# A change to a kernel

A Trainium2 kernel in raw Bass. Each change is traced through the code before it is run; then its result is given, and at the end why.

## The inputs

From the reference program:

~~~python
D_MODEL = 1024
BATCH = 1
SEQ = 256
DEPTH = 2
HEAD_DIM = 64
A_HEADS = 8
B_HEADS = 4
C_HEADS = 4
A_WIDTH = A_HEADS * HEAD_DIM
B_WIDTH = B_HEADS * HEAD_DIM
C_WIDTH = C_HEADS * HEAD_DIM
MIX_WIDTH = A_WIDTH + B_WIDTH + C_WIDTH
MOBA_BLOCK = 256
MOBA_TOPK = 3
MOBA_QCHUNK = 128
RET_CHUNK = 256
MLSTM_CHUNK = 128
PAD_MULT = 256
CONV_K = 4
RMS_EPS = 1e-6
HEAD_NORM_EPS = 1e-5
ROPE_BASE = 10000.0
SPLIT_SIZES = [A_WIDTH] * 4 + [B_WIDTH] * 4 + [C_WIDTH] * 5 + [C_HEADS, C_HEADS]
N_IN = sum(SPLIT_SIZES)
DEPTH_2 = 1
GRID_W = 64
D_MIX = D_MODEL
N_Q_HEADS = 8
N_KV_HEADS = 2
GQA_GROUP = N_Q_HEADS // N_KV_HEADS
ATTN_W = N_Q_HEADS * HEAD_DIM
KV_W = N_KV_HEADS * HEAD_DIM
LRU_W = D_MIX - ATTN_W
LRU_BLOCKS = 8
LRU_BW = LRU_W // LRU_BLOCKS
LRU_C = 8.0
CONV_W = 4
CONV_PAD_L = 2
ROPE_THETA = 10000.0
ROPE_HALF = HEAD_DIM // 2
Q_BLOCK = 128
N_EXPERTS = 32
TOP_K = 4
D_FF = D_MODEL
SWIGLU_ALPHA = 1.702
SWIGLU_LIMIT = 7.0
MOE_BLOCK = 256
NORM_EPS = 1e-5
def setup_inputs(seed=0):
    out = dict(first_inputs(seed))
    for name, value in second_inputs(seed + 1).items():
        if name != "x":
            out[name + "_2"] = value
    return out
def setup_inputs(seed=0):
    import zlib
    import numpy as np
    out = dict(_drawn_inputs(seed))
    spreads = {}
    factors = {'b_gate_2': 8.0, 'b_up_2': 24.172, 'b_down_2': 8.0}
    for name, (base, spread) in spreads.items():
        noise = np.random.default_rng([zlib.crc32(name.encode()), seed]).standard_normal(out[name].shape)
        drawn = base * np.exp(spread * noise) if base else spread * noise
        out[name] = __import__('jax').numpy.asarray(drawn.astype(out[name].dtype))
    for name, factor in factors.items():
        out[name] = (out[name] * factor).astype(out[name].dtype)
    return out
~~~

## The kernel

This version passes the check below. Parts that the changes do not touch are left out, as marked.

~~~python
from contextlib import ExitStack
import numpy as np
import concourse.bass as bass
from concourse import mybir
F32 = mybir.dt.float32
I32 = mybir.dt.int32
U32 = mybir.dt.uint32
ALU = mybir.AluOpType
ACT = mybir.ActivationFunctionType
AX = mybir.AxisListType.X
P = 128
D = 1024
S = 256
TC = S // P
KC = D // P
HD = 64
DEPTH = 2
A_HEADS, B_HEADS, C_HEADS = 8, 4, 4
LRU = 512
LC = LRU // P
Q_HEADS, KV_HEADS = 8, 2
E = 32
TOPK = 4
T = 32
Q = P // T
QD = D // Q
SLOTS = 6
SLOT = 4096
CAUSAL = 3 * P
LRU_C, SWIGLU_ALPHA, SWIGLU_LIMIT = 8.0, 1.702, 7.0
RMS_EPS, HEAD_EPS, NORM_EPS = 1e-6, 1e-5, 1e-5
SCALE = HD ** -0.5
IN_GROUPS = [(4096, 264), (3072, 512), (0, 512), (512, 512), (3584, 512),
             (1024, 512), (1536, 512), (2048, 512), (2560, 512)]
LAYER_TURNS = 12
IN2_GROUPS = [(768, 512), (512, 256), (0, 512), (1280, 512)]
BLOCK2_TURNS = 6
GATE_UP_LOADS = [(w, h) for h in range(2) for w in ("w_gate_2", "w_up_2")]
DOWN_LOADS = [("w_down_2", h) for h in range(2)]
EXPERT_TURNS = len(GATE_UP_LOADS) + len(DOWN_LOADS)
TR_L, PJ_L, SC_L = 16, 18, 27
ARG_L, RES_L, POW_L = 8, 11, 3
OUT_L = 4
PJ_0, OUT_0 = 5, 2
STEPS_L = 107
A_STEPS = 3
HIDDEN = 2 * (S // T) - 1
RING = 9
RING_EXPERTS = 3
MAX_BLOCKS = 64
TABLE = MAX_BLOCKS + S // T
# ... lines 52 to 56 left out
N_ROWS = DEPTH * N_ROWS1 + 68
N_ROW_LOADS, N_PARAM_LOADS = 3, 9 + 6
def shape_constants():
# ... lines 60 to 94 left out
    t["hid_at"] = np.tile(((np.arange(MAX_BLOCKS) + HIDDEN - 1) % HIDDEN * QD).astype(f), (P, 1))
    t["slot_iota"] = np.tile(np.arange(T, dtype=f), (P, Q))
    t["iota64"] = np.tile(np.arange(TABLE, dtype=f), (P, 1))
    t["filled"] = np.tile(np.concatenate([[-1.0], T * np.arange(1, S // T)]).astype(f), (P, 1))
# ... lines 99 to 104 left out
def build(nc, ins, out):
    consts_at = ins["consts_at"]
    ctx = ExitStack()
    with ctx:
        def sb(name, shape, dt=F32):
            return ctx.enter_context(nc.sbuf_tensor(name, shape, dt))
        def sem(name):
            return ctx.enter_context(nc.semaphore(name))
        ring = sb("ring", [P, SLOTS + 2, SLOT])
        def before(slot, at, shape):
            n = int(np.prod(shape))
            a = ring[:, SLOTS + slot, at:at + n]
            dims = "abc"[:len(shape)]
            return a.rearrange(f"p ({' '.join(dims)}) -> p {' '.join(dims)}", **dict(zip(dims, shape)))
        const = sb("const", [P, ins["consts"].shape[1]])
        def K(name):
            a, n = consts_at[name]
            return const[:, a:a + n]
        ident, ones = K("ident"), K("ones")
        x_mem = sb("x_mem", [P, TC * D + 6 * CAUSAL + 8 * S + C_HEADS * CAUSAL])
# ... lines 125 to 149 left out
        vgB = before(0, 2048, (TC, 512))
        agT = before(0, 0, (4, S))
        eg = before(0, 1024, (4, S))
        eB = before(0, 3072, (TC, 256))
        qkA = mem1[:, :].rearrange("p (c s) -> p c s", c=8)
        rawC = mem2[:, :].rearrange("p (c s) -> p c s", c=4)
        rawB = mem2[:, 0:4 * S].rearrange("p (c s) -> p c s", c=4)
        rotB = mem3[:, 0:4 * S].rearrange("p (c s) -> p c s", c=4)
        qkC = mem3[:, 4 * S:].rearrange("p (c s) -> p c s", c=4)
        wC = mem4[:, :].rearrange("p (h n) -> p h n", h=C_HEADS)
        sB = wC
        prob = mem5[:, 0:4 * CAUSAL].rearrange("p (h n) -> p h n", h=4)
        probT = mem5[:, 4 * CAUSAL:].rearrange("p (h n) -> p h n", h=2)
        rw = mem5[0:C_HEADS, :].rearrange("p (r n) -> p r n", r=9)
        xn_flat = xn[:, :, :].rearrange("p c d -> p (c d)")
        yBC = xn_flat[:, 0:512].rearrange("p (g d) -> p g d", d=HD)
        tmp = xn_flat[:, 512:1024].rearrange("p (g d) -> p g d", d=HD)
        eC = xn_flat[:, 1024:2048].rearrange("p (c n) -> p c n", c=TC)
        def four(a):
            return a.rearrange("p (c s) -> p c s", c=4)
        free_at = consts_at["swap"][0]
        lraw = mem2[:, :].rearrange("p (c s) -> p c s", c=4)
        xc, sq2 = four(mem3[:, 0:4 * S]), four(mem3[:, 4 * S:8 * S])
        flat2 = lambda a: a[:, :, :].rearrange("p c n -> p (c n)")
        gate = [[four(mem1[:, 0:4 * S]), four(mem1[:, 4 * S:8 * S])], [four(flat2(vA)), four(flat2(vgB))]]
        decay2 = [agT, eg]
        gel = four(xn_flat[:, 0:4 * S])
        lru_w = mem5[:, 0:2048].rearrange("p (u n) -> p u n", u=16)
        p2 = mem5[:, 0:2048].rearrange("p (h n) -> p h n", h=4)
        qk = mem4[:, 0:1280].rearrange("p (c h d) -> p c h d", c=TC, h=Q_HEADS + KV_HEADS)
        v2 = vC[:, :, :, :].rearrange("p c h d -> p (c h d)")[:, 0:2 * P].rearrange("p (c n) -> p c n", c=TC)
        rot1 = xn_flat[:, 1024:1664].rearrange("p (h d) -> p h d", d=HD)
        rot2 = mem2[:, 0:640].rearrange("p (h d) -> p h d", d=HD)
        qkT = const[:, free_at:free_at + 5 * S].rearrange("p (c s) -> p c s", c=5)
        pT2 = const[:, free_at + 5 * S:free_at + 9 * S].rearrange("p (j n) -> p j n", j=2)
        ao = four(xn_flat[:, 4 * S:8 * S])
        sqL, sqA = gate[1][1], sq2
        neg2, sum2, half_b = small[:, 80:88], small[:, 88:96], small[:, 192:208]
        def score_banks(pair):
            return PJ[0:2] if pair == 1 else SC
        def lam(i):
            return small[:, 136 + 8 * i:144 + 8 * i]
        top_at = sb("top_at", [P, TC, 8], U32)
        n_blocks, n_first = sb("n_blocks", [P, E], I32), sb("n_first", [P, E], I32)
# ... lines 194 to 196 left out
        def piece(*shape):
            n = int(np.prod(shape))
            a = mem2[:, at[0]:at[0] + n]
            at[0] += n
            return a if len(shape) == 1 else a.rearrange("p (c n) -> p c n", c=shape[0])
# ... lines 202 to 228 left out
        bank = [ctx.enter_context(nc.psum_tensor(f"bank{i}", [P, 512], F32)) for i in range(8)]
        PJ, TR, SC = bank[0:4], bank[4:6], bank[6:8]
        LB = [bank[6], bank[7], bank[4], bank[5]]
        OUT = [bank[2], bank[3], bank[6], bank[7]]
        GB, UB, YB, XGB = bank[0], bank[1], bank[4], bank[5]
        HTB, XTB = YB[:, 0:QD], YB[:, QD:2 * QD]
        x_in, consts_in = [sem(f"x_in{c}") for c in range(TC)], sem("consts_in")
        rows_in = sem("rows_in")
        ident_in = sem("ident_in")
        params_in, roww_in = sem("params_in"), sem("roww_in")
        w_in_slot = [sem(f"w_in_slot{i}") for i in range(SLOTS + 2)]
        expert_in = [sem(f"expert_in{i}") for i in range(RING)]
        half_used, down_used = sem("half_used"), sem("down_used")
        banks_clear = sem("banks_clear")
        load_begun = sem("load_begun")
        x_ready = sem("x_ready")
        xn_ready = sem("xn_ready")
        xw_ready = sem("xw_ready")
        tr_ready, tr_used = sem("tr_ready"), sem("tr_used")
        pj_ready, pj_used = sem("pj_ready"), sem("pj_used")
        sc_ready, sc_used = sem("sc_ready"), sem("sc_used")
        out_ready = sem("out_ready")
        act_arg, act_res = sem("act_arg"), sem("act_res")
        pow_arg, pow_res = sem("pow_arg"), sem("pow_res")
        probs_ready = sem("probs_ready")
        qkC_ready, rotB_ready = sem("qkC_ready"), sem("rotB_ready")
        yC_ready, yB_ready = sem("yC_ready"), sem("yB_ready")
        fills = sem("fills")
        dve_step = sem("dve_step")
        xc_ready, lru_w_in, lru_w_zero = sem("xc_ready"), sem("lru_w_in"), sem("lru_w_zero")
        qk_ready, lru_ready, y2_ready = sem("qk_ready"), sem("lru_ready"), sem("y2_ready")
        bias_in, bdown_in, wr_in = sem("bias_in"), sem("bdown_in"), sem("wr_in")
        mask_ready, gates_ready, count_ready = sem("mask_ready"), sem("gates_ready"), sem("count_ready")
        tables_ready, first_ready = sem("tables_ready"), sem("first_ready")
        out_done = sem("out_done")
        ex = {n: sem("ex_" + n) for n in
              ("sel", "xs", "xs_out", "xt", "xt_out", "g", "uc", "gc", "eg", "h", "ht", "ht_out", "hs", "y", "y_out", "sum", "added",
               "selg", "gt", "gt_out", "bsel", "out")}
        class Steps:
            def __init__(self, eng, s, base=0):
                self.eng, self.s, self.base, self.n = eng, s, base, 0
            def go(self, i):
                i.then_inc(self.s, 1)
                self.n += 1
            def wait(self):
                self.eng.wait_ge(self.s, self.base + self.n)
            def do(self, i):
                self.go(i)
                self.wait()
        param_loads = []
        def param(dst, src):
            param_loads.append((dst, src))
# ... lines 281 to 304 left out
            def load(slot, dst, src):
                sp.dma_start(dst, src).then_inc(w_in_slot[slot], 16)
            def load_cols(slot, w, c0, n):
                load(slot, ring[:, slot, 0:KC * n].rearrange("p (k n) -> p k n", n=n),
                     w[:, c0:c0 + n].rearrange("(k p) n -> p k n", p=P))
            def slot_free(turn, l):
                if turn >= SLOTS:
                    sp.wait_ge(pj_ready, l * PJ_L + (PJ_0 + 2 * (turn - SLOTS + 1)))
                elif turn in (3, 4):
                    sp.wait_ge(out_ready, l * OUT_L + (OUT_0 - 4 + turn))
                else:
                    sp.wait_ge(pj_ready, l * PJ_L + [1, 3, 5, 0, 0, 1][turn])
                sp.sem_inc(load_begun, 1)
# ... lines 318 to 338 left out
            def load_turn(e, at, n):
                name, h = (GATE_UP_LOADS + DOWN_LOADS)[at]
                src = ins[name][0, e, 512 * h:512 * (h + 1), :]
                sp.dma_start(weight_slot[n % RING], src.rearrange("a (p c) n -> p (a c n)", p=P)).then_inc(expert_in[n % RING], 16)
            def load_of(n):
                if n < 4:
                    return 0, n
                if n >= E * EXPERT_TURNS - 2:
                    return E - 1, n - E * EXPERT_TURNS + EXPERT_TURNS
                e, at = divmod(n - 4, EXPERT_TURNS)
                return (e + 1, at) if at < 4 else (e, at)
            def free_before_experts(n):
                if n < 4:
                    sp.wait_ge(pj_ready, PJ_0 + DEPTH * PJ_L + [2, 4, 6, 16][n])
                elif n < 6:
                    sp.wait_ge(out_ready, OUT_0 + OUT_L * DEPTH + n)
                elif n == 6:
                    sp.wait_ge(x_ready, 2 * DEPTH + 6)
                elif n == 7:
                    sp.wait_ge(out_ready, OUT_0 + OUT_L * DEPTH + 6)
                else:
                    sp.wait_ge(xn_ready, DEPTH + 2)
                    sp.wait_ge(out_ready, OUT_0 + OUT_L * DEPTH + 7)
# ... lines 362 to 396 left out
        def _(pool):
            def load(dst, src, s):
                pool.dma_start(dst, src).then_inc(s, 16)
            pool.memset(vC[:, :, :, HD:HD + 1], 1.0).then_inc(fills, 1)
            minus_half = small[:, 224:256]
            pool.memset(minus_half, -0.5).then_inc(fills, 1)
            load(wr[:, :, :], ins["w_router_2"][0].rearrange("(k p) n -> p k n", p=P), wr_in)
            load(roww[:, :], ins["final_norm_w"].partition_broadcast(P), roww_in)
            def power(n, count):
                pool.wait_ge(pow_arg, count)
                pool.tensor_tensor(small[:, 32:32 + n], small[:, 0:n], minus_half[:, 0:n], ALU.pow).then_inc(pow_res, 1)
            pool.wait_ge(fills, 2)
            with pool.Fori(0, DEPTH) as l:
                for i, n in enumerate((2, 8, 8)):
                    power(n, l * POW_L + (i + 1))
            base_pow = DEPTH * POW_L
            pow_count = [base_pow]
            def power2(n):
                pow_count[0] += 1
                power(n, pow_count[0])
            pool.wait_ge(sc_ready, DEPTH * SC_L)
            pool.memset(lru_w[:, :, :], 0.0).then_inc(lru_w_zero, 1)
            power2(4)
            pool.wait_ge(x_ready, 2 * DEPTH + 4)
            load(roww[:, :], ins["norm2_g_2"][0].partition_broadcast(P), roww_in)
            power2(20)
            power2(4)
            pool.wait_ge(x_ready, 2 * DEPTH + 6)
            load(bias[0:E, :], ins["b_gate_2"][0], bias_in)
            load(bias[E:2 * E, :], ins["b_up_2"][0], bias_in)
            load(bdown[:, :], ins["b_down_2"][0], bdown_in)
            power2(2)
            pool.wait_ge(xn_ready, DEPTH + 2)
            load(roww[:, :], ins["final_g_2"].partition_broadcast(P), roww_in)
            def next_hidden(j):
                at = pool.value_load(hid_at[0:1, bass.ds(j + 1, 1)], min_val=0, max_val=(HIDDEN - 1) * QD)
                pool.wait_ge(ex["ht_out"], j + 3)
                pool.wait_ge(ex["y"], j + 1)
                pool.tensor_copy(hT_sb, hT_all[:, bass.ds(at, QD)]).then_inc(ex["hs"], 1)
            pool.wait_ge(count_ready, 5)
            blocks = pool.value_load(n_total[0:1, 0:1], min_val=E, max_val=MAX_BLOCKS - 1)
            with pool.Fori(0, blocks) as j:
                next_hidden(j)
            power2(2)
        @block.scalar
        def _(act):
            A = nc.scalar.activation
            act.dma_start(x[:, 1, :], ins["x"][0, P:2 * P, :]).then_inc(x_in[1], 16)
            for dst, src in row_loads:
                act.dma_start(dst, src).then_inc(rows_in, 16)
            act.wait_ge(fills, 2)
            A(small[:, 255:256], small[:, 224:225], ACT.Square)
            def squares(s, ready, src, unread, at=64):
                for c in range(TC):
                    act.wait_ge(s, ready + (c + 1))
                    i = A(unread[:, c, :], src[:, c, :], ACT.Square, accum_out=small[:, at + c:at + 1 + c])
                i.then_inc(act_res, 1)
            with act.Fori(0, DEPTH) as l:
                def unit(u):
                    act.wait_ge(pj_ready, l * PJ_L + (PJ_0 + u + 1))
                    return PJ[u % 4]
                def used(i):
                    i.then_inc(pj_used, 1)
                def arg(n):
                    act.wait_ge(act_arg, l * ARG_L + n)
                def result(i):
                    i.then_inc(act_res, 1)
                def softmax_exp(pair):
                    arg(5 + pair)
                    for h in (2 * pair, 2 * pair + 1):
                        for j, (a, b) in enumerate(((0, P), (P, CAUSAL))):
                            n = 2 * (h % 4) + j
                            i = A(prob[:, h % 4, a:b], prob[:, h % 4, a:b], ACT.Exp, bias=small[:, 96 + n:97 + n],
                                  accum_out=small[:, 104 + n:105 + n])
                    result(i)
# ... lines 472 to 494 left out
                for pair in range(2):
                    act.wait_ge(sc_used, l * SC_L + (pair + 1))
                    w = wC[:, 2 * pair:2 * pair + 2, :]
                    result(A(w, w, ACT.Exp, scale=-1.0))
# ... lines 499 to 506 left out
                softmax_exp(1)
                act.wait_ge(qkC_ready, l + 1)
                for c in range(2):
                    b = unit(12 + c)[:, :].rearrange("p (c s) -> p c s", c=2)
# ... lines 511 to 521 left out
            n_arg = [DEPTH * ARG_L]
            def arg2():
                n_arg[0] += 1
                act.wait_ge(act_arg, n_arg[0])
            def unit2(u):
                act.wait_ge(pj_ready, DEPTH * PJ_L + PJ_0 + u + 1)
                return PJ[u % 4]
            def used2(i):
                i.then_inc(pj_used, 1)
            act.wait_ge(lru_w_zero, 1)
            for g, name in enumerate(("lru_wa_2", "lru_wi_2")):
                for d in range(2):
                    for j in range(2):
                        act.dma_start(lru_w[HD * j:HD * (j + 1), 8 * d + 4 * g:8 * d + 4 * g + 4, HD * j:HD * (j + 1)],
                                      ins[name][0, d].rearrange("(c j) i o -> j i c o", j=2)[j]).then_inc(lru_w_in, 16)
            squares(x_ready, 2 * DEPTH, x, mem3[:, :].rearrange("p (c d) -> p c d", c=TC))
            squares(xw_ready, 0, xn, mem1[:, :].rearrange("p (c d) -> p c d", c=TC), 66)
            arg2()
            A(lam(1), lam(0), ACT.Exp).then_inc(act_res, 1)
            arg2()
            A(lam(3), lam(2), ACT.Ln).then_inc(act_res, 1)
            for c in range(2):
# ... lines 544 to 546 left out
                b = unit2(2 + c)
                A(qk[:, c, 8:10, :], b[:, 0:P].rearrange("p (g d) -> p g d", d=HD), ACT.Copy)
                used2(A(v2[:, c, :], b[:, P:2 * P], ACT.Copy))
            for c in range(TC):
                b = unit2(4 + c)
                used2(A(qk[:, c, 0:8, :].rearrange("p (j g) d -> p g j d", g=2),
                        b[:, :].rearrange("p (g j d) -> p g j d", g=2, d=HD), ACT.Copy))
            for d in range(2):
                for g in range(2):
                    for h in range(2):
                        b = unit2(6 + 4 * d + 2 * g + h)
                        for j in range(2):
                            c = 2 * h + j
                            i = A(gate[d][g][:, c, :], b[:, S * j:S * (j + 1)], ACT.Tanh, scale=0.5,
                                  bias=half_b[:, 8 * g + 4 * d + c:8 * g + 4 * d + c + 1])
                        used2(i)
            for d in range(2):
                arg2()
                A(decay2[d][:, :, :], gate[d][0][:, :, :], ACT.Exp)
                A(gate[d][0][:, :, :], gate[d][0][:, :, :], ACT.Tanh).then_inc(act_res, 1)
            for pair in range(4):
                if pair == 2:
                    for d in range(2):
                        arg2()
                        A(gate[d][0][:, :, :], gate[d][0][:, :, :], ACT.Sqrt, scale=-1.0).then_inc(act_res, 1)
                    for c in range(2):
                        b = unit2(14 + c)
                        used2(A(gel[:, 2 * c:2 * c + 2, :], b[:, :].rearrange("p (c s) -> p c s", c=2),
                                ACT.Gelu_apprx_tanh))
                arg2()
                for j in range(2):
                    for c in range(TC):
                        n = 2 * j + c
                        i = A(p2[:, 2 * (pair % 2) + j, S * c:S * (c + 1)], score_banks(pair)[j][:, S * c:S * (c + 1)], ACT.Exp,
                              scale=SCALE, bias=neg2[:, 4 * (pair % 2) + n:4 * (pair % 2) + n + 1],
                              accum_out=sum2[:, 4 * (pair % 2) + n:4 * (pair % 2) + n + 1])
                i.then_inc(act_res, 1)
            for dst, src in ((sqL, gate[0][0]), (sqA, ao)):
                arg2()
                A(dst[:, :, :], src[:, :, :], ACT.Square).then_inc(act_res, 1)
            squares(x_ready, 2 * DEPTH + 4, x, xn)
            arg2()
            for c in range(TC):
                i = A(expL[:, c, :], logits[:, c, :], ACT.Exp, bias=negL[:, c:c + 1])
            i.then_inc(act_res, 1)
            act.wait_ge(ex["xs"], 1)
            by_chunk = lambda a: a.rearrange("q (p c) -> q c p", c=2)
            as_chunks = lambda a: a.rearrange("q (c p) -> q c p", c=2)
            A(as_chunks(xs_sb), by_chunk(GB[:, 0:QD]), ACT.Copy).then_inc(ex["xs_out"], 1)
            act.sem_inc(ex["ht_out"], 1)
            act.wait_ge(ex["xs"], 2)
            act.wait_ge(ex["xt"], 1)
            A(as_chunks(xs_sb), by_chunk(XGB[:, 0:QD]), ACT.Copy).then_inc(ex["xs_out"], 1)
            act.wait_ge(count_ready, 5)
            def turned_hidden(j):
                at = act.value_load(hid_at[0:1, bass.ds(j, 1)], min_val=0, max_val=(HIDDEN - 1) * QD)
                act.wait_ge(ex["ht"], j + 1)
                A(hT_all[:, bass.ds(at, QD)], HTB, ACT.Copy).then_inc(ex["ht_out"], 1)
            def gate_up(j):
                act.wait_ge(ex["g"], j + 1)
                A(u_sb, UB[2 * T:4 * T, :], ACT.Copy).then_inc(ex["uc"], 1)
                A(xT, XTB, ACT.Copy).then_inc(ex["xt_out"], 1)
                act.wait_ge(ex["gc"], j + 1)
                A(tanh_g, g_sb, ACT.Tanh, scale=SWIGLU_ALPHA / 2).then_inc(ex["eg"], 1)
                act.wait_ge(ex["xs"], j + 3)
                A(as_chunks(xs_sb), by_chunk(XGB[:, 0:QD]), ACT.Copy).then_inc(ex["xs_out"], 1)
            blocks = act.value_load(n_total[0:1, 0:1], min_val=E, max_val=MAX_BLOCKS - 1)
# ... lines 614 to 618 left out
            for c in range(TC):
                act.wait_ge(ex["out"], 1)
                for h in range(2):
                    n = 2 * c + h
# ... lines 623 to 625 left out
        def _(pe):
            mm = nc.tensor.matmul
            tp = nc.tensor.transpose
            def arrived(slot, n):
                pe.wait_ge(w_in_slot[slot], n * 16)
            def slot_cols(slot, n):
                return ring[:, slot, 0:KC * n].rearrange("p (k n) -> p k n", n=n)
            def project_T(b, w, c, n=2):
                for j in range(n):
                    for k in range(KC):
                        i = mm(b[:, S * j:S * j + S], w[:, k, P * (c + j):P * (c + j + 1)], hT[:, k, :],
                               start=(k == 0), stop=(k == KC - 1))
                return i
            def project(b, w, c, n):
                for k in range(KC):
                    i = mm(b[:, 0:n], hT[:, k, P * c:P * (c + 1)], w[:, k, 0:n], start=(k == 0), stop=(k == KC - 1))
                return i
            def causal_scores(b, stationary, moving, r):
                mm(b[:, 0:S], stationary[r:r + HD, 0:P], moving[r:r + HD, :], start=True, stop=True)
                return mm(b[:, S:CAUSAL], stationary[r:r + HD, P:S], moving[r:r + HD, P:S], start=True, stop=True,
                          skip_group_check=True)
# ... lines 647 to 652 left out
            with pe.Fori(0, DEPTH) as l:
                def pj(u):
                    if u >= 4:
                        pe.wait_ge(pj_used, l * PJ_L + (u - 3))
                    return PJ[u % 4]
                def tr(u):
                    pe.wait_ge(tr_used, l * TR_L + max(u, 1))
                    return TR[u % 2]
                def sc(u):
                    if u >= 2:
                        pe.wait_ge(sc_used, l * SC_L + (u - 1))
                    return SC[u % 2]
                def group(g, kind, parts=(0, 1)):
                    slot, n = g % SLOTS, IN_GROUPS[g][1]
                    arrived(slot, l * in_loads[slot] + (g // SLOTS + 1))
                    w = slot_cols(slot, n)
                    for j in parts:
                        b = pj(2 * g + j)
                        i = project_T(b, w, 2 * j) if kind == "T" else project(b, w, j, n)
                        i.then_inc(pj_ready, 1)
                def a_scores(pair):
                    u = [6, 10, 12, 15][pair]
                    banks = [sc(u), sc(u + 1)]
                    q, k = qkA[:, pair, :], qkA[:, 4 + pair, :]
                    for j in range(2):
                        for b, r in zip(banks, (0, HD)):
                            i = mm(b[:, P * j:CAUSAL if j else P], q[r:r + HD, P * j:P * (j + 1)],
                                   k[r:r + HD, 0:P * (j + 1)], start=True, stop=True, skip_group_check=True)
                            if j:
                                i.then_inc(sc_ready, 1)
                def a_turn(pair):
                    pe.wait_ge(probs_ready, l * 4 + (pair + 1))
                    for h in (2 * pair, 2 * pair + 1):
                        b = tr([6, 8, 10, 13][pair] + h % 2)
                        for j in range(3):
                            i = tp(b[:, P * j:P * (j + 1)], prob[:, h % 4, P * j:P * (j + 1)], ident)
                        i.then_inc(tr_ready, 1)
                def a_out(pair):
                    b = sc([14, 17, 24, 25][pair])
                    pe.wait_ge(tr_used, l * TR_L + [9, 11, 13, 16][pair])
                    for kc in range(2):
                        for j in range(2):
                            h = 2 * pair + j
                            src = probT[:, j, 0:S] if kc == 0 else probT[:, j, S:CAUSAL]
                            i = mm(b[HD * j:HD * (j + 1), P * kc:S], vA[:, kc, HD * h:HD * (h + 1)], src,
                                   start=(kc == 0), stop=(kc == 1), skip_group_check=True)
                    i.then_inc(sc_ready, 1)
# ... lines 700 to 774 left out
                def out_rows(k, lhs, first=False):
                    for c in range(TC):
                        for h in range(2):
                            mm(PJ[2 * c + h][:, :], lhs[:, P * c:P * (c + 1)], w_out[h][:, k, :], start=first, stop=False)
# ... lines 779 to 824 left out
            def tr2():
                pe.wait_ge(tr_used, tr_n[0] - 1)
                tr_n[0] += 1
                return TR[tr_n[0] % 2]
            def pj2(u):
                if u >= 4:
                    pe.wait_ge(pj_used, DEPTH * PJ_L + u - 3)
                return PJ[u % 4]
            def turn_tokens(s, ready, src):
                pe.wait_ge(s, ready)
                for u in range(4):
                    b = tr2()
                    for k in (2 * u, 2 * u + 1):
                        for c in range(TC):
                            o = S * (k - 2 * u) + P * c
                            i = tp(b[:, o:o + P], src[:, c, P * k:P * (k + 1)], ident)
                    i.then_inc(tr_ready, 1)
                pe.wait_ge(tr_used, tr_n[0])
            def group2(g, kind, u, parts=(0, 1)):
                slot, n = g, IN2_GROUPS[g][1]
                arrived(slot, DEPTH * in_loads[slot] + 1)
                w = slot_cols(slot, n)
                for j in parts:
                    b = pj2(u + j)
                    i = project_T(b, w, 2 * j) if kind == "T" else project(b, w, j, n)
                    i.then_inc(pj_ready, 1)
# ... lines 851 to 857 left out
            pe.wait_ge(lru_w_in, 16 * 8)
            pe.wait_ge(xc_ready, 1)
            for u in range(8):
                b = pj2(6 + u)
# ... lines 862 to 865 left out
            def scores2(pair):
                if pair == 1:
                    pe.wait_ge(pj_used, DEPTH * PJ_L + 14)
                elif pair > 1:
                    pe.wait_ge(act_res, DEPTH * RES_L + [7, 11][pair - 2])
                for c in range(TC):
                    for j in range(2):
                        r = HD * j
                        i = mm(score_banks(pair)[j][:, S * c:S * (c + 1)], qkT[r:r + HD, pair, P * c:P * (c + 1)],
                               qkT[r:r + HD, 4, :], start=True, stop=True, skip_group_check=True)
                        if c:
                            i.then_inc(sc_ready, 1)
# ... lines 878 to 889 left out
            def turn2(pair):
                pe.wait_ge(probs_ready, DEPTH * 4 + pair + 1)
                for j in range(2):
                    b = tr2()
                    for kc in range(2):
                        for c in range(TC):
                            i = tp(b[:, S * kc + P * c:S * kc + P * (c + 1)],
                                   p2[:, 2 * (pair % 2) + j, S * c + P * kc:S * c + P * (kc + 1)], ident)
                    i.then_inc(tr_ready, 1)
            def out2(pair):
                pe.wait_ge(tr_used, tr_n[0])
                b = tr2()
                r = HD * (pair % 2)
                for j in range(2):
                    for kc in range(2):
                        i = mm(b[r:r + HD, S * j:S * (j + 1)], v2[:, kc, HD * j:HD * (j + 1)],
                               pT2[:, j, S * kc:S * (kc + 1)], start=(kc == 0), stop=(kc == 1), skip_group_check=True)
                i.then_inc(tr_ready, 1)
            w = [slot_cols(4, 512), slot_cols(5, 512)]
            def attn_rows(ks, first):
                pe.wait_ge(y2_ready, 1 if first else 2)
                for n, k in enumerate(ks):
                    for c in range(TC):
                        for h in range(2):
                            i = mm(PJ[2 * c + h][:, :], yT[:, k, P * c:P * (c + 1)], w[h][:, k, :],
                                   start=(first and n == 0), stop=(not first and n == 1))
                return i
# ... lines 917 to 930 left out
            def lru_rows(n):
                c, h = n // 2, n % 2
                for k in range(4, 8):
                    i = mm(LB[n][:, :], yT[:, k, P * c:P * (c + 1)], w[h][:, k, :], start=(k == 4), stop=(k == 7))
                i.then_inc(out_ready, 1)
# ... lines 936 to 952 left out
            def contracted(a, q):
                return a.rearrange("k (h p b c) -> k h b p c", h=2, b=2, c=2)[:, q // 2, q % 2, :, :]
            def pairs_of(a):
                return a.rearrange("s (p c) -> s p c", c=2)
            def gather(dst):
                for c in range(TC):
                    for q in range(Q):
                        i = mm(pairs_of(dst[quarter[q], 0:QD]), sel[:, c, :], contracted(xn[:, c, :], q), start=(c == 0),
                               stop=(c == TC - 1), skip_group_check=True)
                return i
            def turn_tokens2(dst, src):
                for c in range(2):
                    i = tp(dst[:, P * c:P * (c + 1)], src[:, P * c:P * (c + 1)], ident)
                return i
            def gate_up_bank(q):
                return (GB if q < 2 else UB)[quarter[q], :]
            def gate_up_product(gate, up, h, chunks):
                w = [a.rearrange("p (c n) -> p c n", c=4) for a in (gate, up)]
                for c in chunks:
                    at = P * (c % 2) + T * (2 * h + c // 2)
                    for q in range(Q):
                        i = mm(gate_up_bank(q), xT[:, at:at + T], w[q // 2][:, c, 512 * (q % 2):512 * (q % 2 + 1)],
                               start=False, stop=(h == 1 and c == 3), skip_group_check=True)
                return i
            def down_product(slot, h):
                w = slot.rearrange("p (c n) -> p c n", c=4)
                for c in range(4):
                    at = 2 * T * c + T * h
                    for q in range(Q):
                        i = mm(YB[quarter[q], 0:QD], hT_sb[:, at:at + T], w[:, c, cols_of[q]], start=(h == 0 and c == 0),
                               stop=(h == 1 and c == 3), skip_group_check=True)
                return i
            def biases():
                for q in range(Q):
                    of = slice(E * (q // 2), E * (q // 2 + 1))
                    mm(gate_up_bank(q), bsel[of, :], bias[of, 512 * (q % 2):512 * (q % 2 + 1)], start=True, stop=False,
                       skip_group_check=True)
            def add_up(turn):
                for q in range(Q):
                    c = (q + turn) % 2
                    half = slice(QD * (q % 2), QD * (q % 2 + 1))
                    i = mm(OUT[2 * c + q // 2][:, half], gT[quarter[q], P * c:P * (c + 1)], y_sb[quarter[q], :],
                           start=False, stop=False, skip_group_check=True)
                return i
# ... lines 997 to 1063 left out
            def turn_hidden():
                for c in range(4):
                    i = tp(HTB[:, 2 * T * c:2 * T * (c + 1)], h_sb[:, P * c:P * (c + 1)], ident[0:2 * T, 0:2 * T])
                return i
# ... lines 1068 to 1100 left out
            def table(t, one, low, high):
                return pe.value_load(t[0:1, one], min_val=low, max_val=high)
            def arrived_load(n, rounds=0):
                pe.wait_ge(expert_in[n % RING], (rounds * (RING_EXPERTS * EXPERT_TURNS // RING) + (n // RING + 1)) * 16)
                return weight_slot[n % RING]
            def gate_up_then_down(e, one, at, rounds):
                before_e = table(n_first, one(e - 1), 0, MAX_BLOCKS - 2)
                downs = table(n_blocks, one(e - 1), 1, S // T)
                count = table(n_blocks, one(e), 1, S // T)
                weights = lambda t: arrived_load(4 + EXPERT_TURNS * at + t, rounds)
                first = before_e + downs
                with pe.Fori(0, count) as b:
                    gate_up(before_e, first + b, weights)
                with pe.Fori(0, downs) as b:
                    down(first + count, before_e + b, weights)
# ... lines 1116 to 1142 left out
        def _(v):
            tt, ts, stt = v.tensor_tensor, v.tensor_scalar, v.scalar_tensor_tensor
            def bc(a, n):
                return a.unsqueeze(2).to_broadcast([a.shape[0], a.shape[1], n])
            for c in range(TC):
# ... lines 1148 to 1152 left out
            with v.Fori(0, DEPTH) as l:
                st = Steps(v, dve_step, l * STEPS_L)
                def arg(i):
                    i.then_inc(act_arg, 1)
                def result(n):
                    v.wait_ge(act_res, l * RES_L + n)
                def tr(u):
                    v.wait_ge(tr_ready, l * TR_L + (u + 2))
                    return TR[u % 2]
                def tr_done(i):
                    i.then_inc(tr_used, 1)
                def sc(u):
                    v.wait_ge(sc_ready, l * SC_L + (u + 1))
                    return SC[u % 2]
                def sc_done(i):
                    i.then_inc(sc_used, 1)
                def gated(out, tanh, z):
                    return stt(out=out, in0=tanh, scalar=1.0, in1=z, op0=ALU.add, op1=ALU.mult)
                def head_norm(w, gate, nth, ready):
                    s = small[:, 128:136]
                    flat = yBC.rearrange("p (c h) d -> p c (h d)", c=TC)
# ... lines 1174 to 1238 left out
                result(4)
                gated(qkC[:, :, :], eg[:, :, :], qkC[:, :, :]).then_inc(qkC_ready, 1)
                acol, emcol = small[:, 80:88], small[:, 88:96]
                b = tr(5)
# ... lines 1243 to 1266 left out
                def a_softmax(pair):
                    neg = small[:, 96 + 4 * (pair % 2):100 + 4 * (pair % 2)]
                    for j in range(2):
                        h = 2 * pair + j
                        b = sc([6, 10, 12, 15][pair] + j)
                        sc_done(stt(out=prob[:, h % 4, :], in0=K("dist"), scalar=-(2.0 ** (-8.0 * (h + 1) / A_HEADS)),
                                    in1=b[:, 0:CAUSAL], op0=ALU.mult, op1=ALU.add))
                        v.wait_ge(sc_used, l * SC_L + ([6, 10, 12, 15][pair] + j + 1))
                        st.go(v.tensor_reduce(neg[:, 2 * j:2 * j + 1], prob[:, h % 4, 0:P], AX, ALU.max))
                        st.go(v.tensor_reduce(neg[:, 2 * j + 1:2 * j + 2], prob[:, h % 4, P:CAUSAL], AX, ALU.max))
                    st.wait()
                    arg(ts(neg, neg, -1.0, None, ALU.mult))
                def a_normalise(pair):
                    result(8 + pair)
                    s = small[:, 104 + 4 * (pair % 2):108 + 4 * (pair % 2)]
                    st.do(v.reciprocal(s, s))
                    for j in range(2):
                        h = (2 * pair + j) % 4
                        st.go(ts(prob[:, h, 0:P], prob[:, h, 0:P], s[:, 2 * j:2 * j + 1], None, ALU.mult))
                        i = ts(prob[:, h, P:CAUSAL], prob[:, h, P:CAUSAL], s[:, 2 * j + 1:2 * j + 2], None, ALU.mult)
                        if j:
                            i.then_inc(probs_ready, 1)
                        else:
                            st.go(i)
                def a_turned(pair):
                    for j in range(2):
                        b = tr([6, 8, 10, 13][pair] + j)
                        tr_done(v.tensor_copy(probT[:, j, :], b[:, 0:CAUSAL]))
                def a_gate(pair):
                    b = sc([14, 17, 24, 25][pair])
                    sc_done(stt(out=agT[:, pair, :], in0=b[:, 0:S], scalar=0.5, in1=agT[:, pair, :], op0=ALU.mult,
                                op1=ALU.mult))
# ... lines 1299 to 1373 left out
            n_pow, n_tr = [DEPTH * POW_L], [1 + DEPTH * TR_L]
            def arg2(i):
                i.then_inc(act_arg, 1)
            def result2():
                res.n += 1
                res.wait()
            def powered(i):
                i.then_inc(pow_arg, 1)
                n_pow[0] += 1
                v.wait_ge(pow_res, n_pow[0])
            def tr2():
                n_tr[0] += 1
                v.wait_ge(tr_ready, n_tr[0])
                return TR[n_tr[0] % 2]
            def tr2_done(i):
                i.then_inc(tr_used, 1)
            def rstd(eps):
                powered(ts(small[:, 0:2], small[:, 64:66], 1.0 / D, eps, ALU.mult, ALU.add))
            def turned_tokens(scale):
                for u in range(4):
                    b = tr2()
                    if scale is None:
                        tr2_done(v.tensor_copy(hT[:, 2 * u:2 * u + 2, :], b[:, :].rearrange("p (c s) -> p c s", c=2)))
                    else:
                        st.go(ts(hT[:, 2 * u, :], b[:, 0:S], scale(2 * u), None, ALU.mult))
                        tr2_done(ts(hT[:, 2 * u + 1, :], b[:, S:512], scale(2 * u + 1), None, ALU.mult))
# ... lines 1400 to 1443 left out
            for j in range(4):
                for c in range(LC):
                    if j == 0:
                        i = ts(xc[:, c, :], lraw[:, c, 0:S], col("conv_w", c), col("conv_b", c), ALU.mult, ALU.add)
                    else:
                        i = stt(out=xc[:, c, :], in0=lraw[:, c, j:j + S], scalar=col("conv_w", 4 * j + c), in1=xc[:, c, :],
                                op0=ALU.mult, op1=ALU.add)
                    i.then_inc(xc_ready, 1) if (j, c) == (3, 3) else st.go(i)
                if j < 3:
                    st.wait()
            v.wait_ge(xc_ready, 1)
            for c in range(TC):
                f = qk[:, c, :, :]
# ... lines 1457 to 1461 left out
                for a, n in ((0, Q_HEADS), (Q_HEADS, KV_HEADS)):
                    g = qk[:, c, a:a + n, :]
                    w = qkw[:, 1 if a else 0, :].unsqueeze(1).to_broadcast([P, n, HD])
                    st.go(tt(g, g, w, ALU.mult))
                st.wait()
                table = lambda name: K(name)[:, HD * c:HD * (c + 1)]
                st.go(tt(rot1, f, table("rope_cos").unsqueeze(1).to_broadcast([P, 10, HD]), ALU.mult))
                pairs = lambda a: a.rearrange("p h (a t i) -> p h a t i", a=2, t=2)
                sin = table("rope_sin").rearrange("p (a t i) -> p a t i", a=2, t=2)
                for t in range(2):
                    for a in range(2):
                        st.go(tt(pairs(rot2)[:, :, a, t, :], pairs(f)[:, :, a, 1 - t, :],
                                 sin[:, a, t, :].unsqueeze(1).to_broadcast([P, 10, 16]), ALU.mult))
                st.wait()
                st.do(tt(f, rot1, rot2, ALU.add))
            n_pow[0] += 1
            v.wait_ge(pow_res, n_pow[0])
            for c in range(TC):
                f = qk[:, c, :, :]
                i = tt(f, f, bc(small[:, 32 + 10 * c:42 + 10 * c], HD), ALU.mult)
                i.then_inc(qk_ready, 1) if c else st.go(i)
            for d in range(2):
                v.wait_ge(pj_used, DEPTH * PJ_L + 10 + 4 * d)
                c8 = lam(5)[:, 4 * d:4 * d + 4].unsqueeze(2).to_broadcast([P, LC, S])
                arg2(stt(out=gate[d][0][:, :, :], in0=gate[d][0][:, :, :], scalar=1.0, in1=c8, op0=ALU.add, op1=ALU.mult))
                st.go(stt(out=gate[d][1][:, :, :], in0=gate[d][1][:, :, :], scalar=1.0, in1=xc[:, :, :], op0=ALU.add,
                          op1=ALU.mult))
                if d == 0:
                    b = tr2()
                    tr2_done(v.tensor_copy(qkT[:, 4, :], b[:, 0:S]))
                    for n in range(2):
                        b = tr2()
                        tr2_done(v.tensor_copy(qkT[:, 2 * n:2 * n + 2, :], b[:, :].rearrange("p (c s) -> p c s", c=2)))
            def one_minus_a2(d):
                t = gate[d][0][:, :, :]
                st.do(tt(sq2[:, :, :], decay2[d][:, :, :], decay2[d][:, :, :], ALU.mult))
                arg2(stt(out=t, in0=sq2[:, :, :], scalar=1.0, in1=t, op0=ALU.add, op1=ALU.mult))
                v.wait_ge(act_arg, DEPTH * ARG_L + 7 + d)
            def recurrence(d):
                st.do(stt(out=gate[d][1][:, :, :], in0=gate[d][1][:, :, :], scalar=0.5, in1=gate[d][0][:, :, :],
                          op0=ALU.mult, op1=ALU.mult))
                way = (lambda a: a[:, ::-1]) if d else (lambda a: a)
                for c in range(LC):
                    st.go(v.tensor_tensor_scan(way(gate[d][0][:, c, :]), way(decay2[d][:, c, :]), way(gate[d][1][:, c, :]),
                                               0.0, ALU.mult, ALU.add))
            def weighted(src, key, chunks, first, ready):
                for n, c in enumerate(chunks):
                    i = ts(yT[:, first + c, :], src[:, c, :], col(key, c), None, ALU.mult)
                    i.then_inc(ready, 1) if n == len(chunks) - 1 else st.go(i)
            def maxima2(pair):
                neg = neg2[:, 4 * (pair % 2):4 * (pair % 2) + 4]
                v.wait_ge(sc_ready, DEPTH * SC_L + 2 * pair + 2)
                for j in range(2):
                    scores = score_banks(pair)[j][:, :].rearrange("p (c k) -> p c k", c=2)
                    st.go(v.tensor_reduce(neg[:, 2 * j:2 * j + 2], scores, AX, ALU.max))
                st.wait()
                arg2(ts(neg, neg, -SCALE, None, ALU.mult))
            def normalise2(pair):
                result2()
                s = sum2[:, 4 * (pair % 2):4 * (pair % 2) + 4]
                st.do(v.reciprocal(s, s))
                for j in range(2):
                    a = p2[:, 2 * (pair % 2) + j, :].rearrange("p (c k) -> p c k", c=2)
                    i = tt(a, a, bc(s[:, 2 * j:2 * j + 2], S), ALU.mult)
                    i.then_inc(probs_ready, 1) if j else st.go(i)
            def turned2(pair):
                for j in range(2):
                    b = tr2()
                    tr2_done(v.tensor_copy(pT2[:, j, :], b[:, :]))
            def out2(pair):
                b = tr2()
                r, c = HD * (pair % 2), pair // 2
                tr2_done(v.tensor_copy(ao[r:r + HD, c:c + 3:2, :], b[r:r + HD, :].rearrange("p (j s) -> p j s", j=2)))
            maxima2(0)
            maxima2(1)
            result2()
            result2()
            one_minus_a2(0)
            normalise2(0)
            one_minus_a2(1)
            turned2(0)
            normalise2(1)
            maxima2(2)
# ... lines 1545 to 1558 left out
            v.wait_ge(wr_in, 16)
            st.do(tt(wr[:, :, :], wr[:, :, :], bc(col("norm2", 0, KC), E), ALU.mult))
            lru = gate[0][0]
            st.wait()
            st.do(tt(lru[:, :, :], lru[:, :, :], gate[1][0][:, :, :], ALU.add))
            arg2(tt(lru[:, :, :], lru[:, :, :], gel[:, :, :], ALU.mult))
            out2(2)
            turned2(3)
# ... lines 1567 to 1569 left out
            r, c = HD * (3 % 2), 3 // 2
            arg2(v.tensor_copy(ao[r:r + HD, c:c + 3:2, :], b[r:r + HD, :].rearrange("p (j s) -> p j s", j=2)))
            v.wait_ge(act_arg, DEPTH * ARG_L + 12)
            v.sem_inc(tr_used, 1)
# ... lines 1574 to 1590 left out
            def select(at0, at1, ready):
                st2.go(ts(sel[:, 0, :], iota[:, 0:T], at0, None, ALU.is_equal))
                ts(sel[:, 1, :], iota[:, 0:T], at1, None, ALU.is_equal).then_inc(ready, 1)
# ... lines 1594 to 1629 left out
            st.do(v.reciprocal(rsum, rsum))
            tt(gates, gates, bc(rsum, E), ALU.mult).then_inc(gates_ready, 1)
            v.wait_ge(gates_ready, 1)
            st.go(ts(half_gates, gates, 0.5, None, ALU.mult))
# ... lines 1634 to 1655 left out
            st.do(ts(of_expert, blocks[0:2 * E, :], block_0, None, ALU.is_ge))
            stt(out=of_expert, in0=blocks[0:2 * E, :], scalar=block_1, in1=of_expert, op0=ALU.is_lt, op1=ALU.mult).then_inc(tables_ready, 1)
            b = tr2()
            tr2_done(ts(placeT, b[0:E, 0:S], slot_0[0:E, :], None, ALU.add))
# ... lines 1660 to 1693 left out
            def gate_up(j, step):
# ... lines 1695 to 1707 left out
                st2.do(stt(out=u_sb, in0=u_sb, scalar=1.0, in1=g_sb, op0=ALU.add, op1=ALU.mult))
                v.wait_ge(ex["eg"], j + 1)
                stt(out=chunked(h_sb), in0=natural(tanh_g), scalar=1.0, in1=natural(u_sb), op0=ALU.add,
                    op1=ALU.mult).then_inc(ex["h"], 1)
                assert st2.n == A_STEPS, f"A_STEPS = {st2.n}"
            def down(j):
                for c in range(TC):
                    i = ts(selg[:, c, :], iota, slot_at[:, c, bass.ds(j, 1)], slot_gate[:, c, bass.ds(j, 1)], ALU.is_equal,
                           ALU.mult)
                    i.then_inc(ex["selg"], 1)
                v.wait_ge(ex["gt"], j + 1)
                v.wait_ge(ex["added"], j + 1)
                v.tensor_copy(gT, XGB[:, 0:S]).then_inc(ex["gt_out"], 1)
                v.wait_ge(ex["y"], j + 2)
                v.tensor_copy(y_sb, YB[:, 0:QD]).then_inc(ex["y_out"], 1)
            def number(t, one, low, high):
                return v.value_load(t[0:1, one], min_val=low, max_val=high)
# ... lines 1725 to 1751 left out
_INS = ['x', 'norm_w', 'w_in', 'conv_w', 'conv_b', 'gate_bias', 'ret_norm_w', 'mlstm_norm_w', 'w_out', 'final_norm_w',
# ... lines 1753 to 1755 left out
def kernel(**inputs):
# ... lines 1757 to 1761 left out
    for name in _INS + ["consts"]:
        a = np.ascontiguousarray(tables if name == "consts" else inputs[name])
        arrays[f"in_{name}_dram"] = a
        args[name] = nc.dram_tensor(f"in_{name}_dram", a.shape, mybir.dt.from_np(a.dtype), kind="ExternalInput").ap()
    args["consts_at"] = where
    out = nc.dram_tensor("out_0_dram", (1, S, D), F32, kind="ExternalOutput").ap()
# ... lines 1768 to 1771 left out
~~~

## The check

Each version is built for the chip and then run in the instruction-level simulator with its race detector on. The run must end, and the outputs must be finite and agree with the reference within bounds. A version can fail by a data race, a semaphore race, a deadlock, NaN or inf, wrong values, a read of memory that it has not written, or a refusal by the build. The simulator fills memory that was never written with NaN and refuses most reads of bytes that still belong to an earlier tile.

## Change 1, to the kernel above

~~~diff
--- before.py
+++ after.py
@@ -172,7 +172,7 @@
         xc, sq2 = four(mem3[:, 0:4 * S]), four(mem3[:, 4 * S:8 * S])
         flat2 = lambda a: a[:, :, :].rearrange("p c n -> p (c n)")
         gate = [[four(mem1[:, 0:4 * S]), four(mem1[:, 4 * S:8 * S])], [four(flat2(vA)), four(flat2(vgB))]]
-        decay2 = [agT, eg]
+        decay2, decay_sq = [agT, eg], [sq2, xc]
         gel = four(xn_flat[:, 0:4 * S])
         lru_w = mem5[:, 0:2048].rearrange("p (u n) -> p u n", u=16)
         p2 = mem5[:, 0:2048].rearrange("p (h n) -> p h n", h=4)
@@ -250,7 +250,8 @@
         out_ready = sem("out_ready")
         act_arg, act_res = sem("act_arg"), sem("act_res")
         pow_arg, pow_res = sem("pow_arg"), sem("pow_res")
-        probs_ready = sem("probs_ready")
+        probs_ready, sums_inverse, squares_ready = sem("probs_ready"), sem("sums_inverse"), sem("squares_ready")
+        decay_ready = sem("decay_ready")
         qkC_ready, rotB_ready = sem("qkC_ready"), sem("rotB_ready")
         yC_ready, yB_ready = sem("yC_ready"), sem("yB_ready")
         fills = sem("fills")
@@ -420,6 +421,15 @@
             pool.wait_ge(x_ready, 2 * DEPTH + 4)
             load(roww[:, :], ins["norm2_g_2"][0].partition_broadcast(P), roww_in)
             power2(20)
+            def scaled(pair):
+                pool.wait_ge(sums_inverse, pair + 1)
+                for j in range(2):
+                    a = p2[:, 2 * (pair % 2) + j, :].rearrange("p (c k) -> p c k", c=2)
+                    s = sum2[:, 4 * (pair % 2) + 2 * j:4 * (pair % 2) + 2 * j + 2].unsqueeze(2).to_broadcast([P, 2, S])
+                    i = pool.tensor_tensor(a, a, s, ALU.mult)
+                i.then_inc(probs_ready, 1)
+            for pair in range(4):
+                scaled(pair)
             power2(4)
             pool.wait_ge(x_ready, 2 * DEPTH + 6)
             load(bias[0:E, :], ins["b_gate_2"][0], bias_in)
@@ -562,8 +572,10 @@
                         used2(i)
             for d in range(2):
                 arg2()
-                A(decay2[d][:, :, :], gate[d][0][:, :, :], ACT.Exp)
+                A(decay2[d][:, :, :], gate[d][0][:, :, :], ACT.Exp).then_inc(decay_ready, 1)
                 A(gate[d][0][:, :, :], gate[d][0][:, :, :], ACT.Tanh).then_inc(act_res, 1)
+                act.wait_ge(decay_ready, d + 1)
+                A(decay_sq[d][:, :, :], decay2[d][:, :, :], ACT.Square).then_inc(squares_ready, 1)
             for pair in range(4):
                 if pair == 2:
                     for d in range(2):
@@ -1494,8 +1506,8 @@
                         tr2_done(v.tensor_copy(qkT[:, 2 * n:2 * n + 2, :], b[:, :].rearrange("p (c s) -> p c s", c=2)))
             def one_minus_a2(d):
                 t = gate[d][0][:, :, :]
-                st.do(tt(sq2[:, :, :], decay2[d][:, :, :], decay2[d][:, :, :], ALU.mult))
-                arg2(stt(out=t, in0=sq2[:, :, :], scalar=1.0, in1=t, op0=ALU.add, op1=ALU.mult))
+                v.wait_ge(squares_ready, d + 1)
+                arg2(stt(out=t, in0=decay_sq[d][:, :, :], scalar=1.0, in1=t, op0=ALU.add, op1=ALU.mult))
                 v.wait_ge(act_arg, DEPTH * ARG_L + 7 + d)
             def recurrence(d):
                 st.do(stt(out=gate[d][1][:, :, :], in0=gate[d][1][:, :, :], scalar=0.5, in1=gate[d][0][:, :, :],
@@ -1519,11 +1531,7 @@
             def normalise2(pair):
                 result2()
                 s = sum2[:, 4 * (pair % 2):4 * (pair % 2) + 4]
-                st.do(v.reciprocal(s, s))
-                for j in range(2):
-                    a = p2[:, 2 * (pair % 2) + j, :].rearrange("p (c k) -> p c k", c=2)
-                    i = tt(a, a, bc(s[:, 2 * j:2 * j + 2], S), ALU.mult)
-                    i.then_inc(probs_ready, 1) if j else st.go(i)
+                v.reciprocal(s, s).then_inc(sums_inverse, 1)
             def turned2(pair):
                 for j in range(2):
                     b = tr2()
~~~

### Trace

1. Hunks in order.
- Names: `decay_sq = [sq2, xc]`, two [P, 4, 256] views of `mem3` (`sq2` at 4S:8S, `xc` at 0:4S).
- Semaphores: `sums_inverse`, `squares_ready` and `decay_ready` are new, all starting at 0.
- Pool: `scaled(pair)` for four pairs between `power2(20)` and the next `power2(4)`. It touches `p2` and `sum2`, and increments `probs_ready`.
- ScalarE: the `Exp` into `decay2[d]` increments `decay_ready`. After the `Tanh`, a `Square` writes `decay_sq[d]` and increments `squares_ready`.
- VectorE `one_minus_a2`: its square of the decay is removed, and it now waits for `squares_ready` and reads `decay_sq[d]`.
- VectorE `normalise2`: only the reciprocal stays, incrementing `sums_inverse`.

2. Operand legality. The Pool multiply takes `p2` (in `mem5`) and `sum2` (in `small`), both SBUF, so the ban on GpSimd in PSUM is not touched. The broadcast `s` is [P, 2] unsqueezed and widened to [P, 2, 256], which matches `a` = [P, 2, 256]. The ScalarE `Square` reads `agT` or `eg` and writes `mem3`, all SBUF and [P, 4, 256]. This closes.

3. Pool queue order: can `scaled` block a power that VectorE needs earlier? The 20-value power serves `qk`, through `small[:, 32 + 10 * c...]`, and VectorE waits for it before `qk_ready`. That comes ahead of `maxima2(0)`. The following `power2(4)` comes after the four pairs. The last normalisation precedes the output squares `sqL` and `sqA`, each with two arguments after the softmax pairs on ScalarE. The VectorE lines that raise `pow_arg` for that power are left out, but the ScalarE order puts `sqL`/`sqA` after pair 3's exponentials. No cycle appears in the printed lines.

4. `probs_ready` counts. PE waits for `DEPTH * 4 + pair + 1` = 9, 10, 11, 12. VectorE's layer loop contributes 4 per layer, 8 in all. Pool adds one per pair, after `sums_inverse` reaches 1, 2, 3, 4, and VectorE raises those only after the whole layer loop. So the increment that meets 9 can only be Pool's first. Only the j=1 multiply increments. The j=0 and j=1 multiplies use the same partitions, and each Q7 core takes its own share of the first before its share of the second, so completion of the second on all eight cores covers the first. This closes.

5. Reuse of `p2` and `sum2`. Pair 0 uses `sum2[:, 0:4]` and `p2` rows 0 and 1, and pair 2 uses the same. Can ScalarE's pair-2 exponentials overwrite them while Pool still scales pair 0? ScalarE waits for the argument from `maxima2(2)`. VectorE issues that after `turned2(0)`, which waits on `tr_ready`. PE raises that from transposes issued after `probs_ready` = 9, hence after Pool's write. The lines after `maxima2(2)` are partly left out, but pair 3 follows the same pattern with rows 2 and 3. The reciprocal is covered too, since Pool waits for `sums_inverse`. This closes.

6. ScalarE reading its own output: `decay2[d]` is written by the `Exp`, and the `Square` waits for `decay_ready` at d + 1, that is 1 and then 2. Only these two `Exp` instructions increment it. The read-after-write on one engine is therefore guarded.

7. `squares_ready` on VectorE: `one_minus_a2(0)` waits for 1 and `one_minus_a2(1)` for 2, and the writers give them in that order. The `act_arg` count is unchanged: two lam arguments, two gate arguments (3 and 4), maxima 5 and 6, then 7 and 8, matching `7 + d`. The `act_res` count is unchanged too, since the `Tanh` still makes its one increment. Removing the `st.do` also removes a step wait, but the new stt reads `decay_sq[d]` under `squares_ready`, and reads `t`, written by the `Tanh`, after the two `result2()` calls. This closes.

8. d = 0 on the new buffer: `sq2` is `mem3[:, 4S:8S]`. Its previous writer there was ScalarE's own `squares(x_ready, ...)` scratch write. VectorE reads `sq2` before raising argument 7, and the later `sqA` square comes behind further arguments. No other access to `sq2` stands in the printed lines between them. No fault here.

9. d = 1 on the new buffer: who still reads `xc` when ScalarE writes it? There are two readers. The first is PE, whose gate products start after `xc_ready`. ScalarE evacuated units 6 to 13 through `unit2(...)` before this loop, so those products have completed. The second is VectorE:
`arg2(stt(out=gate[d][0]..., in1=c8, ...))`
`st.go(stt(out=gate[d][1][:, :, :], ..., in1=xc[:, :, :], ...))`.

10. Run d = 1 by hand. VectorE waits for `pj_used` and issues the `gate[1][0]` update, whose completion takes `act_arg` to base + 4. It then issues the `gate[1][1]` update, which reads all of `xc` and increments only `dve_step`. ScalarE's `arg2()` for d = 1 waits for base + 4. It then runs `Exp` and `Tanh`, waits for `decay_ready` 2 (its own increment), and writes `xc` with the `Square`. The last VectorE completion known to ScalarE is that of the first stt. The second stt was issued after it.

11. Is there another edge that orders that read before the write? `dve_step` is never waited on by ScalarE. `squares_ready` runs from ScalarE to VectorE, so it orders later VectorE work and not this read. Argument 5, from `maxima2(0)`, would follow the read through `st.wait()`, but ScalarE meets it only in the pair loop, after the `Square`. The block under `if d == 0` adds waits for d = 0 only, on VectorE. No edge exists: the VectorE read of `mem3[:, 0:4S]` and the ScalarE write of the same bytes are unordered. The two activations in between, about 1 µs each for 1024 elements, may usually let the read finish, but that is elapsed time and not an order. The Trainium skill's overview states that engines run in parallel and are ordered only by semaphores. Before the change `xc` had no ScalarE writer at this place, so the hazard is new.

12. Weighing. The Pool part, the counts and the buffer reuse close. The one fault is the write-after-read on `xc` at d = 1, where the argument semaphore is raised one instruction too early to cover the read. It is independent of the schedule as an ordering gap, since no wait separates the two. The detector should report it as a data race on SBUF before any value is compared. The values themselves would probably come out right under ordinary timing, and no hang or refusal is foreseen.

Verdict before the run: it fails with a data race (chance of passing: 5 in 100).

### Result

The version failed with a data race.

~~~text
RaceCondition: Single-core race (core 0)
WRITE(x_mem) without proper synchronization with prior op READ(x_mem) which is DVE instruction #427, but this WRITE is only synchronized with DVE instructions through #426.
Prior Instruction I-3750 : DVE TensorScalarPtr out=[dt.float32@ring_set+26624:[[32768, 128], [1, 1024]]] in=[dt.float32@ring_set+26624:[[32768, 128], [1, 1024]], 1, dt.float32@x_mem_set+4352:[[7936, 128], [1, 1024]]] op0=AluOpType.add reverse0=False op1=AluOpType.mult reverse1=False apply_transpose=False is_tensor_scalar_addr=False is_scalar_tensor_tensor=True is_tensor_tensor_scan=False negate_second_output=False  update:S[dve_step]++1
Current Instruction I-808 : ACT Activation wait:S[decay_ready]>=2 out=[dt.float32@x_mem_set+4352:[[7936, 128], [1, 1024]]] in=[dt.float32@ring_set+25600:[[32768, 128], [1, 1024]], 0, 1, 0] func=ActivationFunctionType.Square  update:S[squares_ready]++1
~~~

## Trying a fix

Steps 9 to 11 found it: the prior DVE READ #427 (I-3750) is the `gate[1][1]` update reading `xc` at `x_mem_set+4352`; #426 raised `act_arg`. The current ACT WRITE (I-808) is the d = 1 `Square`, whose `decay_ready` wait covers only ScalarE's `Exp`.

~~~diff
--- before.py
+++ after.py
@@ -1496,7 +1496,7 @@
                 v.wait_ge(pj_used, DEPTH * PJ_L + 10 + 4 * d)
                 c8 = lam(5)[:, 4 * d:4 * d + 4].unsqueeze(2).to_broadcast([P, LC, S])
-                arg2(stt(out=gate[d][0][:, :, :], in0=gate[d][0][:, :, :], scalar=1.0, in1=c8, op0=ALU.add, op1=ALU.mult))
                 st.go(stt(out=gate[d][1][:, :, :], in0=gate[d][1][:, :, :], scalar=1.0, in1=xc[:, :, :], op0=ALU.add,
                           op1=ALU.mult))
+                arg2(stt(out=gate[d][0][:, :, :], in0=gate[d][0][:, :, :], scalar=1.0, in1=c8, op0=ALU.add, op1=ALU.mult))
                 if d == 0:
                     b = tr2()
~~~

With the two updates exchanged, the instruction that raises `act_arg` follows the `xc` read on VectorE, so ScalarE's existing argument wait covers it. Both updates already stand behind the same `pj_used` wait, and neither reads the other's output. The counts of `act_arg` and `dve_step` stay the same, and `st.wait()` in `maxima2(0)` still covers `gate[d][1]`. The remaining risk is a second fault in the Pool part or in left-out lines. Chance of passing: 87 in 100.

The patched version passed the check.

The pass bears out the cause: with the `xc` read placed before the instruction that raises `act_arg`, the detector reports no race, though the patched version was not run on a chip. The patch cures the fault and keeps the whole change. It gives up an overlap: for both values of d, ScalarE's `Exp` now also waits for the `gate[d][1]` update, which d = 0 does not need.

## Why change 1 failed

The rule, from the message and the overview page of the Trainium skill: a write on one engine to bytes that another engine is to read first must follow that read through one or more semaphores that cover the read's completion.

Nothing orders the pair on a chip either. Only the `Exp` and the `Tanh` stand between the argument and the `Square`, which is elapsed time and not an order; whether a run on a chip would be harmed was not tried. The passing kernel was protected because the squares were written to `sq2`, not to `xc`.

The trace in hindsight. Steps 9 to 11 decided it. One side remark is false: step 3 says that `sqL` and `sqA` have two arguments each, but the printed loop calls `arg2()` once for each, two in all. Nothing in the verdict rests on it. The counts in step 7 recount correctly.

Step 3 rested on left-out lines for `pow_arg`, and step 5 leaned on partly omitted lines after `maxima2(2)`. The patched version keeps the Pool scaling, the `probs_ready` scheme and `squares_ready`, so its simulator pass supports the conclusions of steps 3 to 8 there, but settles nothing about the chip. No second fault showed.

To carry over. When work moves to another engine and its result goes into a reused buffer, find the last reader of that buffer on each other compute engine and check that the write waits, directly or through other engines, for an increment raised by that reader or by a later instruction that its engine completes after it, and not only for one raised by an earlier instruction.
